# Deferral distances for the SiLU and the gate-up product in the MoE expert loop

A Trainium2 kernel in Tile, reviewed for correctness before it was run.

## The reference

~~~python
import jax, jax.numpy as jnp
from jax import lax
import numpy as np
D_MODEL = 1024
BATCH = 1
SEQ = 256
DEPTH = 2
MLA_HEADS = 6
MLA_NOPE = 64
MLA_ROPE = 32
MLA_V = 64
MLA_Q_RANK = 256
MLA_KV_RANK = 128
ATTN_Q_BLOCK = 128
RET_HEADS = 5
RET_DK = 64
RET_DV = 64
RET_CHUNK = 128
MOBA_HEADS = 5
MOBA_DH = 64
MOBA_BLOCK = 256
MOBA_TOPK = 3
MOBA_Q_CHUNK = 64
ROPE_THETA = 10000.0
LN_EPS = 1e-5
RMS_EPS = 1e-6
D_FF = 2816
N_EXPERTS = 8
TOP_K = 2
D_FF_EXPERT = 3584
DN_ALPHA = (2 * DEPTH) ** 0.25
DN_BETA = (8 * DEPTH) ** -0.25
W_MLA_OUT = MLA_HEADS * MLA_V
W_RET_OUT = RET_HEADS * RET_DV
W_MOBA_OUT = MOBA_HEADS * MOBA_DH
MIX_WIDTH = W_MLA_OUT + W_RET_OUT + W_MOBA_OUT
IN_SIZES = (MLA_Q_RANK, MLA_KV_RANK, MLA_ROPE,
            RET_HEADS * RET_DK, RET_HEADS * RET_DK, RET_HEADS * RET_DV, RET_HEADS * RET_DV,
            MOBA_HEADS * MOBA_DH, MOBA_HEADS * MOBA_DH, MOBA_HEADS * MOBA_DH)
D_IN = sum(IN_SIZES)
N_DENSE = (DEPTH + 1) // 2
N_MOE = DEPTH // 2
kernel_name = "hymba_mla_retnet_moba_deepnorm_moe"
def layer_norm(x, g, b):
    xf = x.astype(jnp.float32)
    mu = jnp.mean(xf, -1, keepdims=True)
    var = jnp.mean(jnp.square(xf - mu), -1, keepdims=True)
    return ((xf - mu) * lax.rsqrt(var + LN_EPS) * g.astype(jnp.float32) + b.astype(jnp.float32)).astype(x.dtype)
def rms_norm(x, g):
    xf = x.astype(jnp.float32)
    y = xf * lax.rsqrt(jnp.mean(jnp.square(xf), -1, keepdims=True) + RMS_EPS)
    return (y * g.astype(jnp.float32)).astype(x.dtype)
def rope_tables(n_pos, dim):
    pos = jnp.arange(n_pos, dtype=jnp.float32)
    inv = ROPE_THETA ** (-jnp.arange(0, dim, 2, dtype=jnp.float32) / dim)
    ang = pos[:, None] * inv[None, :]
    return jnp.cos(ang), jnp.sin(ang)
def apply_rope(x, cos, sin):
    shp = (1, cos.shape[0]) + (1,) * (x.ndim - 3) + (cos.shape[1],)
    c = cos.reshape(shp).astype(x.dtype)
    s = sin.reshape(shp).astype(x.dtype)
    x1, x2 = jnp.split(x, 2, axis=-1)
    return jnp.concatenate([x1 * c - x2 * s, x1 * s + x2 * c], axis=-1)
def mla_attention(c_q, c_kv, k_rope, q_norm_g, kv_norm_g, w_uq, w_ukv, cos, sin):
    B, S, _ = c_q.shape
    H, QB = MLA_HEADS, ATTN_Q_BLOCK
    q = (rms_norm(c_q, q_norm_g) @ w_uq).reshape(B, S, H, MLA_NOPE + MLA_ROPE)
    q_nope = q[..., :MLA_NOPE]
    q_pe = apply_rope(q[..., MLA_NOPE:], cos, sin)
    kv = (rms_norm(c_kv, kv_norm_g) @ w_ukv).reshape(B, S, H, MLA_NOPE + MLA_V)
    k_nope, v = kv[..., :MLA_NOPE], kv[..., MLA_NOPE:]
    k_pe = apply_rope(k_rope, cos, sin)
    scale = (MLA_NOPE + MLA_ROPE) ** -0.5
    nq = S // QB
    qn_blocks = q_nope.reshape(B, nq, QB, H, MLA_NOPE).transpose(1, 0, 2, 3, 4)
    qp_blocks = q_pe.reshape(B, nq, QB, H, MLA_ROPE).transpose(1, 0, 2, 3, 4)
    k_pos = jnp.arange(S)
    def block(args):
        qn, qp, start = args
        s = (jnp.einsum('bqhd,bkhd->bhqk', qn, k_nope)
             + jnp.einsum('bqhd,bkd->bhqk', qp, k_pe)).astype(jnp.float32) * scale
        q_pos = start + jnp.arange(QB)
        s = jnp.where(k_pos[None, :] <= q_pos[:, None], s, -jnp.inf)
        p = jax.nn.softmax(s, axis=-1).astype(v.dtype)
        return jnp.einsum('bhqk,bkhd->bqhd', p, v)
    o = lax.map(block, (qn_blocks, qp_blocks, jnp.arange(nq) * QB))
    return o.transpose(1, 0, 2, 3, 4).reshape(B, S, W_MLA_OUT)
def retention(q, k, v, g, cos, sin):
    B, S, _ = q.shape
    H, C = RET_HEADS, RET_CHUNK
    nc = S // C
    f32 = jnp.float32
    q = apply_rope(q.reshape(B, S, H, RET_DK), cos, sin)
    k = apply_rope(k.reshape(B, S, H, RET_DK), cos, sin) * (RET_DK ** -0.5)
    v = v.reshape(B, S, H, RET_DV)
    log_gamma = jnp.log(1.0 - 2.0 ** (-5.0 - jnp.arange(H, dtype=f32)))
    qc = q.reshape(B, nc, C, H, RET_DK)
    kc = k.reshape(B, nc, C, H, RET_DK)
    vc = v.reshape(B, nc, C, H, RET_DV)
    idx = jnp.arange(C, dtype=f32)
    diff = idx[:, None] - idx[None, :]
    decay_in = jnp.where(diff >= 0, jnp.exp(log_gamma[:, None, None] * jnp.maximum(diff, 0.0)), 0.0)
    intra = jnp.einsum('bnihd,bnjhd->bnhij', qc, kc).astype(f32) * decay_in
    o_intra = jnp.einsum('bnhij,bnjhe->bnihe', intra.astype(v.dtype), vc).astype(f32)
    k_decay = jnp.exp(log_gamma[:, None] * (C - 1.0 - idx))
    kv = jnp.einsum('bnjhd,hj,bnjhe->nbhde', kc.astype(f32), k_decay, vc.astype(f32))
    chunk_decay = jnp.exp(log_gamma * C)[None, :, None, None]
    def step(R, kv_n):
        return R * chunk_decay + kv_n, R
    _, R_prev = lax.scan(step, jnp.zeros((B, H, RET_DK, RET_DV), f32), kv)
    q_decay = jnp.exp(log_gamma[:, None] * (idx + 1.0))
    o_cross = jnp.einsum('bnihd,nbhde,hi->bnihe', qc.astype(f32), R_prev, q_decay)
    o = (o_intra + o_cross).reshape(B, S, H, RET_DV)
    mu = jnp.mean(o, -1, keepdims=True)
    var = jnp.mean(jnp.square(o - mu), -1, keepdims=True)
    o = ((o - mu) * lax.rsqrt(var + RMS_EPS)).reshape(B, S, W_RET_OUT)
    return (jax.nn.silu(g.astype(f32)) * o).astype(q.dtype)
def moba_attention(q, k, v):
    B, S, _ = q.shape
    H, dh, BLK, QC = MOBA_HEADS, MOBA_DH, MOBA_BLOCK, MOBA_Q_CHUNK
    f32 = jnp.float32
    nb = -(-S // BLK)
    Sp = nb * BLK
    pad = Sp - S
    def heads(t):
        t = jnp.pad(t.reshape(B, S, H, dh), ((0, 0), (0, pad), (0, 0), (0, 0)))
        return t.transpose(0, 2, 1, 3)
    q, k, v = heads(q), heads(k), heads(v)
    k_blk = k.reshape(B, H, nb, BLK, dh)
    v_blk = v.reshape(B, H, nb, BLK, dh)
    k_mean = jnp.mean(k_blk.astype(f32), axis=3)
    slopes = 2.0 ** (-8.0 * (jnp.arange(H, dtype=f32) + 1.0) / H)
    n_sel = min(MOBA_TOPK, nb - 1)
    scale = dh ** -0.5
    nqc = Sp // QC
    q_chunks = q.reshape(B, H, nqc, QC, dh).transpose(2, 0, 1, 3, 4)
    bi = jnp.arange(B)[:, None, None, None]
    hi = jnp.arange(H)[None, :, None, None]
    blk_off = jnp.arange(BLK)
    def chunk(args):
        qc, start = args
        blk = start // BLK
        q_pos = start + jnp.arange(QC)
        k_own = lax.dynamic_index_in_dim(k_blk, blk, axis=2, keepdims=False)
        v_own = lax.dynamic_index_in_dim(v_blk, blk, axis=2, keepdims=False)
        own_pos = blk * BLK + blk_off
        s_own = (jnp.einsum('bhqd,bhkd->bhqk', qc, k_own).astype(f32) * scale
                 - slopes[:, None, None] * (q_pos[:, None] - own_pos[None, :]).astype(f32))
        s_own = jnp.where(own_pos[None, :] <= q_pos[:, None], s_own, -jnp.inf)
        if n_sel == 0:
            p = jax.nn.softmax(s_own, axis=-1).astype(v.dtype)
            return jnp.einsum('bhqk,bhkd->bhqd', p, v_own)
        gate = jnp.einsum('bhqd,bhnd->bhqn', qc.astype(f32), k_mean)
        gate = jnp.where(jnp.arange(nb) < blk, gate, -jnp.inf)
        _, sel = lax.top_k(gate, n_sel)
        k_sel = k_blk[bi, hi, sel]
        v_sel = v_blk[bi, hi, sel]
        sel_pos = sel[..., None] * BLK + blk_off
        s_sel = (jnp.einsum('bhqd,bhqnkd->bhqnk', qc, k_sel).astype(f32) * scale
                 - slopes[:, None, None, None] * (q_pos[:, None, None] - sel_pos).astype(f32))
        slot_ok = jnp.arange(n_sel) < blk
        s_sel = jnp.where(slot_ok[:, None], s_sel, -jnp.inf)
        s_all = jnp.concatenate([s_sel.reshape(B, H, QC, n_sel * BLK), s_own], axis=-1)
        p = jax.nn.softmax(s_all, axis=-1).astype(v.dtype)
        p_sel = p[..., :n_sel * BLK].reshape(B, H, QC, n_sel, BLK)
        return (jnp.einsum('bhqnk,bhqnkd->bhqd', p_sel, v_sel)
                + jnp.einsum('bhqk,bhkd->bhqd', p[..., n_sel * BLK:], v_own))
    o = lax.map(chunk, (q_chunks, jnp.arange(nqc) * QC))
    o = o.transpose(1, 0, 3, 2, 4).reshape(B, Sp, W_MOBA_OUT)
    return o[:, :S]
def hybrid_mixer(x, w_in, q_norm_g, kv_norm_g, w_uq, w_ukv, beta_mla, beta_moba, w_o,
                 cos_a, sin_a, cos_b, sin_b):
    h = x @ w_in
    splits = [int(s) for s in np.cumsum(IN_SIZES)[:-1]]
    c_q, c_kv, k_rope, rq, rk, rv, rg, mq, mk, mv = jnp.split(h, splits, axis=-1)
    o_a = rms_norm(mla_attention(c_q, c_kv, k_rope, q_norm_g, kv_norm_g, w_uq, w_ukv, cos_a, sin_a), beta_mla)
    o_b = retention(rq, rk, rv, rg, cos_b, sin_b)
    o_c = rms_norm(moba_attention(mq, mk, mv), beta_moba)
    return jnp.concatenate([o_a, o_b, o_c], axis=-1) @ w_o
def swiglu(x, w_gate, w_up, w_down):
    return (jax.nn.silu(x @ w_gate) * (x @ w_up)) @ w_down
def moe_swiglu(x, w_router, w_gate, w_up, w_down):
    B, S, D = x.shape
    xt = x.reshape(B * S, D)
    logits = (xt @ w_router).astype(jnp.float32)
    top_v, top_i = lax.top_k(logits, TOP_K)
    top_w = jax.nn.softmax(top_v, axis=-1)
    gates = jnp.sum(jax.nn.one_hot(top_i, N_EXPERTS, dtype=jnp.float32) * top_w[..., None], axis=1)
    y = jnp.zeros((B * S, D), jnp.float32)
    for e in range(N_EXPERTS):
        y = y + gates[:, e:e + 1] * swiglu(xt, w_gate[e], w_up[e], w_down[e]).astype(jnp.float32)
    return y.astype(x.dtype).reshape(B, S, D)
def setup_inputs(seed: int = 0) -> dict:
    key = jax.random.key(seed)
    ks = jax.random.split(key, 24)
    f32 = jnp.float32
    nrm = lambda k, shp, s: jax.random.normal(k, shp, f32) * s
    x = jax.random.normal(ks[0], (BATCH, SEQ, D_MODEL), f32)
    col_scale = jnp.concatenate([
        jnp.full((s,), DN_BETA if i in (5, 9) else 1.0, f32) for i, s in enumerate(IN_SIZES)])
    w_in = nrm(ks[1], (DEPTH, D_MODEL, D_IN), D_MODEL ** -0.5) * col_scale
    ukv_scale = jnp.tile(jnp.concatenate([jnp.ones((MLA_NOPE,), f32), jnp.full((MLA_V,), DN_BETA, f32)]), MLA_HEADS)
    return {
        "x": x,
        "ln_emb_g": 1.0 + nrm(ks[2], (D_MODEL,), 0.02),
        "ln_emb_b": nrm(ks[3], (D_MODEL,), 0.02),
        "w_in": w_in,
        "q_norm_g": 1.0 + nrm(ks[4], (DEPTH, MLA_Q_RANK), 0.02),
        "kv_norm_g": 1.0 + nrm(ks[5], (DEPTH, MLA_KV_RANK), 0.02),
        "w_uq": nrm(ks[6], (DEPTH, MLA_Q_RANK, MLA_HEADS * (MLA_NOPE + MLA_ROPE)), MLA_Q_RANK ** -0.5),
        "w_ukv": nrm(ks[7], (DEPTH, MLA_KV_RANK, MLA_HEADS * (MLA_NOPE + MLA_V)), MLA_KV_RANK ** -0.5) * ukv_scale,
        "beta_mla": 1.0 + nrm(ks[8], (DEPTH, W_MLA_OUT), 0.02),
        "beta_moba": 1.0 + nrm(ks[9], (DEPTH, W_MOBA_OUT), 0.02),
        "w_o": nrm(ks[10], (DEPTH, MIX_WIDTH, D_MODEL), MIX_WIDTH ** -0.5 * DN_BETA),
        "ln1_g": 1.0 + nrm(ks[11], (DEPTH, D_MODEL), 0.02),
        "ln1_b": nrm(ks[12], (DEPTH, D_MODEL), 0.02),
        "ffn_w_gate": nrm(ks[13], (N_DENSE, D_MODEL, D_FF), D_MODEL ** -0.5 * DN_BETA),
        "ffn_w_up": nrm(ks[14], (N_DENSE, D_MODEL, D_FF), D_MODEL ** -0.5 * DN_BETA),
        "ffn_w_down": nrm(ks[15], (N_DENSE, D_FF, D_MODEL), D_FF ** -0.5 * DN_BETA),
        "router": nrm(ks[16], (N_MOE, D_MODEL, N_EXPERTS), D_MODEL ** -0.5),
        "exp_w_gate": nrm(ks[17], (N_MOE, N_EXPERTS, D_MODEL, D_FF_EXPERT), D_MODEL ** -0.5 * DN_BETA),
        "exp_w_up": nrm(ks[18], (N_MOE, N_EXPERTS, D_MODEL, D_FF_EXPERT), D_MODEL ** -0.5 * DN_BETA),
        "exp_w_down": nrm(ks[19], (N_MOE, N_EXPERTS, D_FF_EXPERT, D_MODEL), D_FF_EXPERT ** -0.5 * DN_BETA),
        "ln2_g": 1.0 + nrm(ks[20], (DEPTH, D_MODEL), 0.02),
        "ln2_b": nrm(ks[21], (DEPTH, D_MODEL), 0.02),
    }
def reference(x, ln_emb_g, ln_emb_b, w_in, q_norm_g, kv_norm_g, w_uq, w_ukv, beta_mla, beta_moba,
              w_o, ln1_g, ln1_b, ffn_w_gate, ffn_w_up, ffn_w_down, router, exp_w_gate, exp_w_up,
              exp_w_down, ln2_g, ln2_b):
    S = x.shape[1]
    cos_a, sin_a = rope_tables(S, MLA_ROPE)
    cos_b, sin_b = rope_tables(S, RET_DK)
    x = layer_norm(x, ln_emb_g, ln_emb_b)
    for l in range(DEPTH):
        mix = hybrid_mixer(x, w_in[l], q_norm_g[l], kv_norm_g[l], w_uq[l], w_ukv[l],
                           beta_mla[l], beta_moba[l], w_o[l], cos_a, sin_a, cos_b, sin_b)
        x = layer_norm(DN_ALPHA * x + mix, ln1_g[l], ln1_b[l])
        if l % 2 == 0:
            j = l // 2
            f = swiglu(x, ffn_w_gate[j], ffn_w_up[j], ffn_w_down[j])
        else:
            j = l // 2
            f = moe_swiglu(x, router[j], exp_w_gate[j], exp_w_up[j], exp_w_down[j])
        x = layer_norm(DN_ALPHA * x + f, ln2_g[l], ln2_b[l])
    return x
_drawn_inputs = setup_inputs
def setup_inputs(seed=0):
    import zlib
    import numpy as np
    out = dict(_drawn_inputs(seed))
    spreads = {}
    factors = {'q_norm_g': 8.0, 'kv_norm_g': 6.28, 'beta_mla': 8.0, 'beta_moba': 8.0}
    for name, (base, spread) in spreads.items():
        noise = np.random.default_rng([zlib.crc32(name.encode()), seed]).standard_normal(out[name].shape)
        drawn = base * np.exp(spread * noise) if base else spread * noise
        out[name] = __import__('jax').numpy.asarray(drawn.astype(out[name].dtype))
    for name, factor in factors.items():
        out[name] = (out[name] * factor).astype(out[name].dtype)
    return out
~~~

## The kernel before

This version read memory that it had not written, or went out of bounds:

~~~text
RuntimeError: Attempt to read data for sbuf tensor hh_5044 (id: 782) accessed memory that's potentially conflicting with
  - hh_4966 (line 570, id: 762)
~~~

Parts that the change does not touch are left out, as marked.

~~~python
import math
from contextlib import ExitStack
import numpy as np
import concourse.bass as bass
import concourse.tile as tile
from concourse import mybir
from concourse._compat import with_exitstack
F32 = mybir.dt.float32
F32R = mybir.dt.float32r
BF16 = mybir.dt.bfloat16
AF = mybir.ActivationFunctionType
ALU = mybir.AluOpType
AX = mybir.AxisListType
PS = bass.MemoryType.PSUM
P = 128
D = 1024
S = 256
KD = D // P
DEPTH = 2
HA, HB, HC = 6, 5, 5
NOPE, ROPE, DV = 64, 32, 64
D_FF = 2816
NE = 8
FE = 3584
ALPHA = (2 * DEPTH) ** 0.25
LN_EPS = 1e-5
RMS_EPS = 1e-6
NEG = -1.0e30
SPL = 5
WR = (0, 0, 0, 0, 4)
EARLY = 12
WT = (3, 4)
START = (False, True, False, True)
R1, R2 = (0, 1), (0, 5)
WF = 6
HBUF = 3
NEXT = (True, False, True, False)
R3 = (0, 7)
WS = (8,3)
FENT = ((0, None, 2), (1, None, SPL))
ORDER = (0, 0, 0, 0, 1, 1, 1, 1, 1, 0, 0, 2)
LAST = (7, 6)
POOL_LO = ()
SILU_N, MULT_N, HT_N, FOLD_N = 5, 5, 4, 2
W_A = 416
W_R = 320
GU_CH = D_FF // 256
FM = FE // 512
IN_A = 0
IN_QK = IN_A + 8 * W_A
IN_QK4 = IN_QK + 8 * 512
IN_MV = IN_QK4 + 8 * 128
IN_RQ = IN_MV + 8 * W_R
IN_RK = IN_RQ + 8 * W_R
IN_RV = IN_RK + 8 * W_R
IN_RG = IN_RV + 8 * W_R
IN_ALL = IN_RG + 8 * W_R
C_MA = 0
C_AL = C_MA + 256
C_DE = C_AL + HC * 256
C_CS = C_DE + HB * 256
C_CB = C_CS + 256
C_SB = C_CB + 2 * 64
C_ALL = C_SB + 2 * 64
M_ID = 0
M_IO = M_ID + 128
M_E8 = M_IO + 128
M_UT = M_E8 + 8
M_ON = M_UT + 128
M_ALL = M_ON + 128
V_Q = 0
V_KV = V_Q + 2 * 2
V_BE = V_KV + 2
V_CA = V_BE + 2 * 8
V_SA = V_CA + 2 * 32
V_ALL = V_SA + 2 * 32
@with_exitstack
def trunk(ctx: ExitStack, tc: tile.TileContext, x, consts, mconsts, vecs, lnrows, w_in, w_uq, w_ukv, w_o,
          ffn_gu, ffn_dn, router, e_gate, e_up, e_down, out):
    nc = tc.nc
    cpool = ctx.enter_context(tc.tile_pool(name="cpool", bufs=1))
    raws = ctx.enter_context(tc.tile_pool(name="raws", bufs=ORDER.count(0)))
    spl = ctx.enter_context(tc.tile_pool(name="spl", bufs=SPL))
    small = ctx.enter_context(tc.tile_pool(name="small", bufs=3))
    acc = ctx.enter_context(tc.tile_pool(name="acc", bufs=4, space=PS))
    wps = ctx.enter_context(tc.tile_pool(name="wps", bufs=4, space=PS))
    def bank(pool, name):
        return pool.tile([P, 512], F32, tag="acc" if pool is acc else "wps", name=name)
    mc = cpool.tile([P, M_UT], F32, name="mc")
    vec = cpool.tile([P, V_ALL], F32, name="vec")
    mhalf = cpool.tile([P, 8], F32, name="mhalf")
    nc.vector.memset(mhalf, -0.5)
    ident = mc[:, M_ID:M_ID + 128]
    utb = cpool.tile([P, P], BF16, name="utb")
    onb = cpool.tile([P, P], BF16, name="onb")
    def load(t, src, eng=None):
        (eng or nc.sync).dma_start(t, src)
        return t
    def chunk(src, n, cut=2048, pools=(raws, raws), parts=1):
        segs = []
        def fetch(pool, tag, a, b, w, **kw):
            t = pool.tile([P, w], F32, tag=tag, name="raw", **kw)
            c = (b - a) // parts
            from_, o = (src, a) if len(src.shape) == 2 else (src[a // 2048], a % 2048)
            for i in range(parts):
                nc.sync.dma_start(t[:, i * c:(i + 1) * c], from_[:, o + i * c:o + (i + 1) * c])
            segs.append((a, b, t))
        for (a, b), pool in zip(((0, cut), (cut, n)) if n > cut else ((0, n),), pools):
            if isinstance(pool, tuple):
                fetch(*pool, a, b, 2048, bufs=3)
            else:
                fetch(pool, "raw", a, b, 2048)
        def cols(o, w):
            for a, b, t in segs:
                if a <= o < b:
                    return t[:, o - a:o - a + w]
        return cols
    plan = []
    last = [None, None]
    def after(*ins):
        st = ExitStack()
        for i in ins:
            st.enter_context(tc.issue_after(i.ins))
        return st
    def split(src, n, lo_eng=None):
        hi = spl.tile([P, 1024], F32R, tag="whi", name="whi")
        lo = spl.tile([P, 1024], F32R, tag="wlo", name="wlo")
        ins, eng = plan.pop(0) if plan else ((), lo_eng)
        with after(*ins):
            last[0] = nc.scalar.copy(hi[:, :n], src)
            last[1] = (eng or nc.vector).tensor_tensor(lo[:, :n], src, hi.bitcast(F32)[:, :n], ALU.subtract)
        return hi, lo
    def hold_splits(*steps):
        plan.clear()
        for ins, eng, n in steps:
            plan.extend([(ins, eng)] * n)
    def mm3(o, ahi, alo, bhi, blo, start, stop):
        nc.tensor.matmul(o, ahi, bhi, start=start, stop=False)
        nc.tensor.matmul(o, ahi, blo, start=False, stop=False)
        return nc.tensor.matmul(o, alo, bhi, start=False, stop=stop)
    def transpose(o, src):
        nc.tensor.transpose(o, src, ident)
    def rpow(o, src, n):
        nc.gpsimd.tensor_tensor(o, src, mhalf[:, :n], ALU.pow)
    def ln_half(r, n, s):
        if n == 0:
            nc.gpsimd.tensor_scalar(s[:, 2:3], s[:, 0:1], -1.0 / 512, None, ALU.mult)
        jk = wps.tile([P, 512], F32, tag="wps", name="jk")
        nc.scalar.activation(jk, r[:, n * 512:(n + 1) * 512], AF.Square, bias=s[:, 2:3], accum_out=s[:, 3 + n:4 + n])
    def ln_sum(r, src, ps, s, scale=ALPHA, halves=(0, 1)):
        for n in halves:
            cs = slice(n * 512, (n + 1) * 512)
            nc.vector.scalar_tensor_tensor(r[:, cs], src[:, cs], scale, ps[n], ALU.mult, ALU.add, accum_out=s[:, n:n + 1])
            ln_half(r, n, s)
    def ln_stats(s):
        nc.vector.tensor_scalar(s[:, 5:6], s[:, 0:1], s[:, 1:2], -1.0 / D, ALU.add, ALU.mult)
        nc.vector.tensor_scalar(s[:, 6:7], s[:, 1:2], s[:, 0:1], 1.0 / D, ALU.subtract, ALU.mult)
        nc.gpsimd.tensor_tensor(s[:, 6:7], s[:, 6:7], s[:, 6:7], ALU.mult)
        nc.gpsimd.tensor_scalar(s[:, 7:8], s[:, 3:4], 1.0 / D, LN_EPS, ALU.mult, ALU.add)
        nc.gpsimd.tensor_tensor(s[:, 7:8], s[:, 7:8], s[:, 6:7], ALU.subtract)
    def ln_norm(r, s, gb, t, o, pool=False):
        g, b = gb
        nc.vector.scalar_tensor_tensor(t, r, s[:, 5:6], g, ALU.add, ALU.mult)
        nc.gpsimd.tensor_scalar(s[:, 8:9], s[:, 4:5], 1.0 / D, s[:, 7:8], ALU.mult, ALU.add)
        pw = nc.gpsimd.tensor_tensor(s[:, 9:10], s[:, 8:9], mhalf[:, :1], ALU.pow)
        for n in range(2):
            cs = slice(n * 512, (n + 1) * 512)
            if pool:
                nc.scalar.activation(t[:, cs], t[:, cs], AF.Copy, scale=s[:, 9:10])
                nm = nc.gpsimd.tensor_tensor(o[:, cs], t[:, cs], b[:, cs], ALU.add)
            else:
                nm = nc.vector.scalar_tensor_tensor(o[:, cs], t[:, cs], s[:, 9:10], b[:, cs], ALU.mult, ALU.add)
        return pw, nm
    def keep_warm(b, rhs, n, lhs=ident):
        for i in range(n):
            nc.tensor.matmul(b[:, 0:256], lhs, rhs[:, 0:256], start=True, stop=True)
    def to_T(src, rhs=None, n=0):
        pts = [bank(wps, "pt") for _ in range(2)]
        keep_warm(pts[0], rhs, n)
        for q, pt in enumerate(pts):
            for j in range(4):
                transpose(pt[:, j * P:(j + 1) * P], src[:, (4 * q + j) * P:(4 * q + j + 1) * P])
        return pts
    def split_T(pts, tt, xhi, xlo, *wait):
# ... lines 185 to 192 left out
    def mixer(l, pool, poolb, cst, xhi, xlo, xres, raw, rest):
# ... lines 194 to 234 left out
        cn = pool.tile([P, 2, 416], F32, tag="cn", name="cn")
        kp = pool.tile([P, 2, 128], F32, tag="kp", name="kp")
        nc.gpsimd.memset(kp, 0.0)
        def post_A(tt, ps):
            ss = small.tile([P, 2], F32, tag="ss", name="ss")
            jk = pool.tile([P, D], BF16, tag="oa", name="jk")
            nc.scalar.activation(jk[:, 0:256], ps[:, 0:256], AF.Square, accum_out=ss[:, 0:1])
            nc.scalar.activation(jk[:, 256:384], ps[:, 256:384], AF.Square, accum_out=ss[:, 1:2])
            ms = small.tile([P, 2], F32, tag="ms", name="ms")
            nc.vector.tensor_scalar(ms[:, 0:1], ss[:, 0:1], 1.0 / 256, RMS_EPS, ALU.mult, ALU.add)
            nc.vector.tensor_scalar(ms[:, 1:2], ss[:, 1:2], 1.0 / 128, RMS_EPS, ALU.mult, ALU.add)
            rs = small.tile([P, 2], F32, tag="rs2", name="rs2")
# ... lines 247 to 251 left out
            t1 = small.tile([P, 32], F32, tag="kr1", name="kr1", bufs=1)
            t2 = small.tile([P, 32], F32, tag="kr2", name="kr2", bufs=1)
# ... lines 254 to 259 left out
        mqk = pool.tile([P, 5, 256], F32, tag="mqk", name="mqk")
        mk4 = pool.tile([64, 256], F32, tag="mk4", name="mk4")
# ... lines 262 to 272 left out
        if l == 0:
            load(cst, consts)
            load(mc[:, M_IO:], mconsts[:, M_IO:M_UT])
            uo = load(pool.tile([P, 2, P], F32, tag="oa", name="uo"), mconsts[:, M_UT:])
# ... lines 277 to 279 left out
        mv = pool.tile([P, 2, W_R], F32, tag="mv_", name="mv_")
# ... lines 281 to 283 left out
        cT = [pool.tile([P, 3, 256], F32R, tag="cqT" + x, name="cT") for x in "hl"]
# ... lines 285 to 299 left out
        kT = poolb.tile([P, HA, 256], F32, tag="kT", name="kT")
        nc.scalar.copy(kT[64:128, :, :], b2[64:128, 256:512].unsqueeze(1).to_broadcast([64, HA, 256]))
        qT = poolb.tile([P, HA, 256], F32, tag="qT", name="qT")
# ... lines 303 to 318 left out
        va = pool.tile([P, 2, 384], F32, tag="va", name="va")
# ... lines 320 to 331 left out
        def softmax_head(h, qT_, kT_, vt, tab, scale, og):
# ... lines 333 to 335 left out
            sm = pool.tile([P, 384], F32, tag="sm", name="sm", bufs=HBUF)
            pr = pool.tile([P, 384], F32, tag="pr", name="pr", bufs=HBUF)
            mx = small.tile([P, 2], F32, tag="mx", name="mx")
            nb = small.tile([P, 2], F32, tag="nb", name="nb")
            su = small.tile([P, 2], F32, tag="su", name="su")
            ri = small.tile([P, 2], F32, tag="ri", name="ri")
# ... lines 342 to 353 left out
            pT = pool.tile([P, 384], F32, tag="pTs", name="pTs", bufs=HBUF)
# ... lines 355 to 360 left out
        mix = [cpool.tile([P, D], F32, tag="r", name="mix", bufs=2) for _ in range(2)]
        def rms_group(og, W, moff):
            for tt in range(2):
                ov = og[:, tt].rearrange("p h d -> p (h d)")
                ss = small.tile([P, 1], F32, tag="ssg", name="ssg")
                jk = pool.tile([P, 384], F32, tag="sm", name="jk", bufs=HBUF)
                nc.scalar.activation(jk[:, :W], ov, AF.Square, accum_out=ss)
                ms = small.tile([P, 1], F32, tag="msg", name="msg")
                nc.vector.tensor_scalar(ms, ss, 1.0 / W, RMS_EPS, ALU.mult, ALU.add)
                rs = small.tile([P, 1], F32, tag="rsg", name="rsg")
# ... lines 371 to 381 left out
        rqk = pool.tile([P, 2, 640], F32, tag="uq", name="rqk")
        def rope(tt, ps, off):
# ... lines 384 to 386 left out
            t12 = pool.tile([P, 2, 5, 64], F32, tag="cn", name="rt", bufs=1)
# ... lines 388 to 397 left out
        oc = pool.tile([P, 2, HC, 64], F32, tag="oc", name="oc")
# ... lines 399 to 401 left out
        oa = pool.tile([P, 2, HA, 64], F32, tag="oa", name="oa")
# ... lines 403 to 405 left out
        rT = pool.tile([P, 5, 256], F32, tag="mqk", name="rT")
        rk4 = pool.tile([64, 256], F32, tag="mk4", name="rk4")
# ... lines 408 to 420 left out
        rv = pool.tile([P, 2, W_R], F32, tag="mv_", name="rv")
        proj_tok(IN_RV, W_R, lambda tt, ps: nc.scalar.copy(rv[:, tt, :], ps[:, :W_R]), kq=3)
        rg = pool.tile([P, 2, W_R], F32, tag="cqTh", name="rg")
# ... lines 424 to 427 left out
        ob_ = pool.tile([P, 2, HB, 64], F32, tag="oc", name="ob_")
        gmv = pool.tile([P, 2, HB, 2], F32, tag="gmv", name="gmv")
        for h in range(HB):
# ... lines 431 to 433 left out
            pT = pool.tile([P, 384], F32, tag="pTs", name="pTs", bufs=HBUF)
# ... lines 435 to 438 left out
            for tt in range(2):
                st = small.tile([P, 6], F32, tag="gst", name="gst", bufs=2)
                nc.vector.bn_stats(st, ob_[:, tt, h, :])
                nc.vector.bn_aggr(gmv[:, tt, h, :], st)
        for tt in range(2):
            ve = small.tile([P, 5], F32, tag="gve", name="gve")
            nc.vector.tensor_scalar_add(ve, gmv[:, tt, :, 1], RMS_EPS)
            rs = small.tile([P, 5], F32, tag="grs", name="grs")
# ... lines 447 to 452 left out
    def mixer_out(l, pool, mix, xres):
        qs = [slice(tt * P, (tt + 1) * P) for tt in range(2)]
        mhi = pool.tile([P, KD, S], F32R, tag="qT", name="mhi")
        mlo = pool.tile([P, KD, S], F32R, tag="kT", name="mlo")
# ... lines 457 to 483 left out
    def residual(ob, xres):
        o = []
        for tt in range(2):
            r = cpool.tile([P, D], F32, tag="r", name="r", bufs=2)
            sums = small.tile([P, 10], F32, tag="sums", name="sums")
# ... lines 489 to 491 left out
    def ffn(pool, xhi, xlo, xres, nxt):
        hts = [[None, None] for _ in range(2)]
        def hh_t(x, j):
            if hts[x][j // 11] is None:
                hts[x][j // 11] = pool.tile([P, 11, S], F32R, tag="h%s%d" % (("hi", "lo")[x], j // 11), name="ht")
            return hts[x][j // 11][:, j % 11, :]
        ob = [[bank(acc, "fo") for _ in range(2)] for _ in range(2)]
        def gu(c):
# ... lines 500 to 512 left out
            for j in range(2):
                sg = pool.tile([P, 256], F32, tag="sg", name="sg", bufs=2)
                nc.scalar.activation(sg, bs[j][:, 0:256], AF.Silu)
                hh = pool.tile([P, 256], F32, tag="hh", name="hh", bufs=2)
# ... lines 517 to 543 left out
        def then(tt, n):
            if n == 0:
                r = cpool.tile([P, D], F32, tag="r", name="r", bufs=2)
                sums = small.tile([P, 10], F32, tag="sums", name="sums")
# ... lines 548 to 555 left out
    def moe(pool, raws2, raws3, r, gb, rw):
# ... lines 557 to 566 left out
        def sm8(name, n=NE, dt=F32):
            return pool.tile([P, 2, n], dt, tag=name, name=name)
        def hh_t():
            return pool.tile([P, 512], F32, tag="hh", name="hh", bufs=2)
# ... lines 571 to 573 left out
        lint = pool.tile([P, NE], mybir.dt.int32, tag="lint", name="lint")
        posds = []
        fold = pool.tile([P, P], F32R, tag="fold", name="fold")
# ... lines 577 to 582 left out
        for tt in range(2):
# ... lines 584 to 596 left out
            lts = pool.tile([NE, P], F32, tag=("pm", "pTm")[tt], name="lts")
# ... lines 598 to 600 left out
            lg = pool.tile([P, NE], F32, tag="lg", name="lg", bufs=2)
# ... lines 602 to 607 left out
        for tt in range(2):
            lg = lgs[tt]
            def top(src, v, nm):
                nc.vector.tensor_reduce(v[:, tt], src, AX.X, ALU.max)
                eq = pool.tile([P, NE], F32, tag=nm + "e", name="eq", bufs=2)
                nc.vector.scalar_tensor_tensor(eq, src, v[:, tt], e8, ALU.is_equal, ALU.mult)
                m = pool.tile([P, 1], F32, tag=nm + "m", name="m", bufs=2)
# ... lines 615 to 618 left out
            l2 = pool.tile([P, NE], F32, tag="l2", name="l2", bufs=2)
# ... lines 620 to 634 left out
        def gather(pr):
            pm = pool.tile([P, 2, 256], F32R, tag="pm", name="pm")
# ... lines 637 to 640 left out
            if pr == 0:
                hold_splits(((), None, 2), ((pw,), nc.gpsimd, 2), ((i1, pw), nc.gpsimd, 1), ((i1, ip), None, 4))
            xgs = [pool.tile([P, KD, P, 2], F32R, tag="xg", name="xg", bufs=3) for j in range(2)]
            def part(k2):
                for hl, src in enumerate((xth, xtl)):
                    b = bank(acc, "gx")
                    for kk in range(2):
                        k = 2 * k2 + kk
                        for tt in range(2):
                            nc.tensor.matmul(b[:, kk * 256:(kk + 1) * 256], src[:, tt, k * P:(k + 1) * P], pm[:, tt, :],
                                             start=(kk == 0 and tt == 0), stop=(kk == 1 and tt == 1))
                    bv = b.rearrange("p (a b) -> p a b", b=256)
                    for j in range(2):
                        o = xgs[j][:, 2 * k2:2 * k2 + 2, :, hl]
                        if j == 0:
                            nc.vector.tensor_copy(o, bv[:, :, 0:P])
                        else:
                            nc.scalar.copy(o, bv[:, :, P:256])
            return pm, xgs, part
        def counts():
            cmax = pool.tile([P, 1], F32, tag="cmax", name="cmax")
            nc.vector.tensor_reduce(cmax, pc[:, 16:24], AX.X, ALU.max)
            cint = pool.tile([P, 1], mybir.dt.int32, tag="cint", name="cint")
            nc.vector.tensor_copy(cint, cmax)
            return cint
        def weights():
            dv, ex, w0, w1, gt = sm8("dv", 1), sm8("ex", 1), sm8("w0", 1), sm8("w1", 1), sm8("gt")
            nc.vector.tensor_tensor(dv, v1, v0, ALU.subtract)
            nc.scalar.activation(ex, dv, AF.Exp)
            nc.vector.tensor_scalar_add(w0, ex, 1.0)
            nc.vector.reciprocal(w0, w0)
            nc.vector.tensor_tensor(w1, ex, w0, ALU.mult)
            nc.vector.tensor_tensor(gates, s0, w0.to_broadcast([P, 2, NE]), ALU.mult)
            nc.vector.tensor_tensor(gt, s1, w1.to_broadcast([P, 2, NE]), ALU.mult)
            nc.vector.tensor_tensor(gates, gates, gt, ALU.add)
            lf, posd = sm8("s1"), sm8("gt")
            for tt in range(2):
                nc.vector.tensor_scalar(lf[:, tt], pc[:, 16:24], 64.5, 64.0, ALU.is_le, ALU.mult)
                nc.vector.memset(lf[:, tt, 0:1], 0.0)
            nc.vector.tensor_copy(lint, lf[:, 0])
            nc.vector.tensor_tensor(posd, posm, lf, ALU.add)
            posds.append(posd)
        def gather2(pr, pm, xgs):
            gs = pool.tile([P, 2], F32, tag="gs", name="gs")
            pT = pool.tile([P, 2, 2, P], F32R, tag="pTm", name="pTm")
            for j in range(2):
                for tt in range(2):
                    nc.vector.tensor_scalar(pm[:, tt, j * P + 64:(j + 1) * P], iota[:, 64:P],
                                            posds[0][:, tt, 2 * pr + j:2 * pr + j + 1], None, ALU.is_equal)
            pmf = pm.bitcast(F32)
            for j in range(2):
                b = bank(acc, "gsb")
                for tt in range(2):
                    nc.tensor.matmul(b[:, 256:264], pmf[:, tt, j * P:(j + 1) * P], gates[:, tt, :], start=(tt == 0), stop=False)
                for tt in range(2):
                    nc.tensor.matmul(b[:, tt * P:(tt + 1) * P], pmf[:, tt, j * P:(j + 1) * P], ident, start=False, stop=(tt == 1))
                nc.vector.tensor_copy(gs[:, j:j + 1], b[:, 256 + 2 * pr + j:257 + 2 * pr + j])
                nc.scalar.copy(pT[:, j, :, :], b[:, 0:256].rearrange("p (a b) -> p a b", b=P))
            return [(gs[:, j:j + 1], pT[:, j]) for j in range(2)]
        nsplit = [0]
        later = []
        def defer(n, fn):
            later.append([n, fn])
        def msplit(src):
            i_ = nsplit[0]
            nsplit[0] += 1
            pool_lo = i_ % 12 in POOL_LO
            t = split(src, 1024, nc.gpsimd if pool_lo else nc.vector)
            if not pool_lo:
                dve[0] = last[1]
            for q in list(later):
                q[0] -= 1
                if q[0] == 0:
                    later.remove(q)
                    q[1]()
            return t
        dve = [None]
        few = [None] * NE
        def load_few(e):
            few[e] = nc.tensor.value_load(lint[0:1, e:e + 1], min_val=0, max_val=64)
        def either(e, heavy, light):
            if few[e] is None:
                return heavy()
            with tc.If(few[e] == 0) as cmp:
                heavy()
            with cmp.Else():
                light()
        def fold_in(b, fl):
            if fl:
                nc.tensor.matmul(b, fold, fl[0], start=False, stop=True, skip_group_check=True)
        def gate_up(e, m, xg, part=None, mid=None):
            hh = hh_t()
            bs = [bank(wps, "eg") for _ in range(2)]
            dyn = few[e] is not None
            if part:
                part(0)
            fls = [[], []]
            def copy_for_fold(g):
                with after(last[0]):
                    fls[g].append(pool.tile([P, 512], F32R, tag="fl", name="fl"))
                    nc.scalar.copy(fls[g][0], bs[g])
            for g, w in enumerate((e_gate, e_up)):
                raw = mchunk(w[e, m], 2 if g == 1 and (e, m) == LAST else 1)
                sp = []
                def four(q):
                    for k in (0, 2, 4, 6)[2 * q:2 * q + 2]:
                        if part and g == 0 and k < 6:
                            part(k // 2 + 1)
                        sp.append(msplit(raw(k * 512, 1024)))
                def heavy(ks=range(KD)):
                    for k in ks:
                        cs = slice(k % 2 * 512, k % 2 * 512 + 512)
                        mm3(bs[g], xg[:, k, :, 0], xg[:, k, :, 1], sp[k // 2][0][:, cs], sp[k // 2][1][:, cs], k == 0, k == 7)
                def light():
                    for k in range(KD):
                        if g == 1 and k == 6:
                            fold_in(bs[0], fls[0])
                        cs = slice(k % 2 * 512, k % 2 * 512 + 512)
                        x2 = xg[:, k, 0:64, :].rearrange("p a b -> p (a b)")
                        nc.tensor.matmul(bs[g], x2, sp[k // 2][0][:, cs], start=(k == 0), stop=False)
                        nc.tensor.matmul(bs[g], x2, sp[k // 2][1][:, cs], start=False, stop=(k == 7))
                if dyn:
                    four(0)
                    four(1)
                    either(e, heavy, light)
                else:
                    for q in range(2):
                        four(q)
                        heavy(range(4 * q, 4 * q + 4))
                if dyn:
                    if g == 0 or (e, m) != LAST:
                        defer(FOLD_N, lambda g=g: copy_for_fold(g))
                    else:
                        copy_for_fold(g)
                if g == 0:
                    if mid:
                        mid()
                    def silu():
                        with after(last[0]):
                            nc.scalar.activation(hh, bs[0], AF.Silu)
                    defer(SILU_N, silu)
            def mult():
                with after(dve[0]):
                    nc.vector.tensor_tensor(hh, bs[1], hh, ALU.mult)
            if e == 0 and m == 0:
                mult()
            elif (e, m) != LAST:
                defer(MULT_N, mult)
            return hh, (lambda: fold_in(bs[1], fls[1])), mult
        def turn(hh, n, o=0):
            b = bank(acc, "ht")
            for j in range(4):
                transpose(b[:, j * P:(j + 1) * P], hh[:, j * P:(j + 1) * P])
            ht = wk[:, o:o + 1024].rearrange("p (a b c) -> p a b c", b=2, c=P)
            def halves():
                bv = b.rearrange("p (a b) -> p a b", b=P)
                with after(last[0]):
                    nc.scalar.copy(ht[:, :, 0], bv)
                with after(dve[0]):
                    nc.vector.tensor_tensor(ht[:, :, 1], bv, ht[:, :, 0].bitcast(F32), ALU.subtract)
            if n:
                defer(n, halves)
            else:
                halves()
            return ht
        def down(e, m, ht, yb, fold_up=None, fe=None, hook=None):
            raw = mchunk(e_down[e, m], 2 if e == NE - 1 and m >= FM - 2 else 1)
            sp = []
            def heavy(js=range(4)):
                for j in js:
                    for n in range(2):
                        cs = slice(n * 512, n * 512 + 512)
                        mm3(yb[n], ht[:, j, 0], ht[:, j, 1], sp[j][0][:, cs], sp[j][1][:, cs], m == 0 and j == 0, m == FM - 1 and j == 3)
            def light():
                for j in range(4):
                    if j == 3 and fold_up and fe == e:
                        fold_up()
                    h2 = ht[:, j].rearrange("p a b -> p (a b)")[:, 0:256:2]
                    for n in range(2):
                        for i in range(2):
                            nc.tensor.matmul(yb[n], h2, sp[j][i][:, n * 512:n * 512 + 512],
                                             start=(m == 0 and j == 0 and i == 0), stop=(m == FM - 1 and j == 3 and i == 1))
            if few[e] is not None:
                sp.extend(msplit(raw(j * D, D)) for j in range(4))
                either(e, heavy, light)
            else:
                for q in range(2):
                    sp.extend(msplit(raw(j * D, D)) for j in (2 * q, 2 * q + 1))
                    heavy((2 * q, 2 * q + 1))
            if fold_up and fe != e and few[fe] is not None:
                with tc.If(few[fe] != 0):
                    fold_up()
            if hook:
                hook()
        def scaled(yb, gs, swap):
            ys_ = []
            for n in range(2):
                o = 1024 * (n if swap else 1 - n)
                yh, yl = [wk[:, o + 512 * i:o + 512 + 512 * i] for i in range(2)]
                nc.scalar.activation(yh, yb[n], AF.Copy, scale=gs)
                nc.vector.scalar_tensor_tensor(yl, yb[n], gs, yh.bitcast(F32), ALU.mult, ALU.subtract)
                ys_.append((yh, yl))
            return ys_
        def scatter(e, ys_, pT):
            for n in range(2):
                for tt in range(2):
                    b = bank(acc, "sc")
                    nc.tensor.matmul(b, pT[:, tt, :], ys_[n][0], start=True, stop=False)
                    nc.tensor.matmul(b, pT[:, tt, :], ys_[n][1], start=False, stop=True)
                    if e == NE - 1:
                        ln_sum(ya[tt], ya[tt], {n: b}, fsums[tt], 1.0, (n,))
                    else:
                        cs = slice(n * 512, (n + 1) * 512)
                        nc.vector.tensor_tensor(ya[tt][:, cs], ya[tt][:, cs], b, ALU.add)
        def ln_rows_bc2():
            o = pool.tile([P, 2, D], F32, tag="xg", name="gb", bufs=3)
            rows = pool.tile([1, 2, D], F32, tag="xg", name="row", bufs=3)
            for n in range(2):
                load(rows[:, n], lnrows[8 + n:9 + n, :])
                nc.gpsimd.partition_broadcast(o[:, n], rows[:, n])
            return [o[:, n] for n in range(2)]
        def overflow():
            cnt = nc.values_load(cint[0:1, 0:1], min_val=0, max_val=S)
            with tc.If(cnt > P):
                wf = raws3.tile([P, 2048], F32, tag="raw", name="wf")
                with tc.For_i(0, NE) as e:
                    pc2 = pool.tile([P, 2, 1], F32, tag="pc2", name="pc2")
                    nc.vector.tensor_copy(pc2, posm[:, :, bass.ds(e, 1)])
                    gc2 = pool.tile([P, 2, 1], F32, tag="gc2", name="gc2")
                    nc.vector.tensor_copy(gc2, gates[:, :, bass.ds(e, 1)])
                    nc.vector.tensor_scalar_add(pc2, pc2, -float(P))
                    pmT = pool.tile([P, 2, 2, P], F32, tag="pm", name="pm2")
                    pm, pT = pmT[:, 0], pmT[:, 1]
                    for tt in range(2):
                        nc.vector.tensor_scalar(pm[:, tt, :], iota, pc2[:, tt, :], None, ALU.is_equal)
                    gs = pool.tile([P, 2], F32, tag="gs2", name="gs2")
                    b = bank(wps, "gsb2")
                    for tt in range(2):
                        nc.tensor.matmul(b[:, 256:257], pm[:, tt, :], gc2[:, tt, :], start=(tt == 0), stop=False)
                    for tt in range(2):
                        nc.tensor.matmul(b[:, tt * P:(tt + 1) * P], pm[:, tt, :], ident, start=False, stop=(tt == 1))
                    nc.vector.tensor_copy(gs[:, 0:1], b[:, 256:257])
                    nc.vector.tensor_copy(pT.rearrange("p a b -> p (a b)"), b[:, 0:256])
                    xg2 = wf[:, 1024:2048].rearrange("p (a b) -> p a b", b=P)
                    for q in range(2):
                        b = bank(wps, "gx2")
                        n = 0
                        for j in range(4):
                            k = 4 * q + j
                            for tt in range(2):
                                for src in (xth, xtl):
                                    nc.tensor.matmul(b[:, j * P:(j + 1) * P], src.bitcast(F32)[:, tt, k * P:(k + 1) * P],
                                                     pm[:, tt, :], start=(n == 0), stop=(n == 15))
                                    n += 1
                        nc.vector.tensor_copy(xg2[:, 4 * q:4 * q + 4, :].rearrange("p a b -> p (a b)"), b)
                    y2 = [bank(acc, "y2") for _ in range(2)]
                    for m in range(FM):
                        hh = hh_t()
                        for g, w in enumerate((e_gate, e_up)):
                            raw = chunk(w[bass.ds(e, 1), m].rearrange("o h p c -> (o h) p c"), 4096)
                            b = bank(wps, "eg2")
                            for k in range(KD):
                                nc.tensor.matmul(b, xg2[:, k, :], raw(k * 512, 512), start=(k == 0), stop=(k == 7))
                            if g == 0:
                                nc.scalar.activation(hh, b, AF.Silu)
                            else:
                                nc.vector.tensor_tensor(hh, b, hh, ALU.mult)
                        b = bank(wps, "ht2")
                        for j in range(4):
                            transpose(b[:, j * P:(j + 1) * P], hh[:, j * P:(j + 1) * P])
                        ht = wf[:, 0:512].rearrange("p (a b) -> p a b", b=P)
                        nc.vector.tensor_copy(ht, b.rearrange("p (a b) -> p a b", b=P))
                        raw = chunk(e_down[bass.ds(e, 1), m].rearrange("o h p c -> (o h) p c"), 4096)
                        for j in range(4):
                            for n in range(2):
                                nc.tensor.matmul(y2[n], ht[:, j, :], raw(j * D + n * 512, 512),
                                                 start=(m == 0 and j == 0), stop=(m == FM - 1 and j == 3))
                    for n in range(2):
                        yf = wf[:, 512:1024]
                        nc.vector.tensor_scalar_mul(yf, y2[n], gs[:, 0:1])
                        for tt in range(2):
                            b = bank(wps, "sc2")
                            nc.tensor.matmul(b, pT[:, tt, :], yf, start=True, stop=True)
                            cs = slice(n * 512, (n + 1) * 512)
                            nc.vector.tensor_tensor(ya[tt][:, cs], ya[tt][:, cs], b, ALU.add)
                for tt in range(2):
                    for n in range(2):
                        nc.vector.tensor_reduce(fsums[tt][:, n:n + 1], ya[tt][:, n * 512:(n + 1) * 512], AX.X, ALU.add)
# ... lines 929 to 932 left out
        fsums = [small.tile([P, 10], F32, tag="sums", name="sums") for _ in range(2)]
# ... lines 934 to 944 left out
        for e in range(NE):
            pr = e // 2
            for m in range(FM):
                def mid():
# ... lines 949 to 954 left out
                    if prev is not None:
                        ht[0] = turn(prev[2], HT_N)
                hh, fold_up, mult = gate_up(e, m, half[pr][1][e % 2], half[0][2] if e == 0 and m == 0 else None, mid)
                if e == 0 and m == 0:
# ... lines 959 to 986 left out
    x3p = ctx.enter_context(tc.tile_pool(name="x3p", bufs=3))
    def x3(dt, name, shape=(P, KD, S)):
        return x3p.tile(list(shape), dt, tag="x3", name=name)
# ... lines 990 to 992 left out
    with tc.tile_pool(name="pre", bufs=1, reuse_waits="tile") as pre:
        cst = pre.tile([P, C_ALL], F32, name="cst")
# ... lines 995 to 998 left out
        class Enter:
            def __init__(self, gb):
                self.gb, self.xres, self.pts = gb, [], []
            def norm(self, r):
                ln_stats(r[1])
                tt = len(self.xres)
                xr = pre.tile([P, D], F32, tag="xr%d" % tt, name="xr")
# ... lines 1006 to 1020 left out
        def start(mp):
            z = mp.tile([P, 256], F32, tag="mk4", name="z")
            nc.gpsimd.memset(z, 0.0)
            keep_warm(bank(wps, "kw"), z, WS[0], z[:, 0:P])
            xin = [cpool.tile([P, D], F32, tag="r", name="r", bufs=2) for _ in range(2)]
# ... lines 1026 to 1034 left out
            def stats(tt):
                st = small.tile([P, 2, 6], F32, tag="xst", name="xst", bufs=2)
                mv = small.tile([P, 4], F32, tag="xmv", name="xmv", bufs=2)
# ... lines 1038 to 1043 left out
            def norm(tt, mv):
                xr = pre.tile([P, D], F32, tag="xr%d" % tt, name="xr")
# ... lines 1046 to 1068 left out
        for l in range(DEPTH):
            with tc.tile_pool(name="mixb%d" % l, bufs=1, reuse_waits="tile") as mpb:
              with tc.tile_pool(name="mix%d" % l, bufs=1, reuse_waits="tile") as mp:
# ... lines 1072 to 1081 left out
            if l == 0:
                with tc.tile_pool(name="ffn", bufs=1, reuse_waits="tile") as fp:
# ... lines 1084 to 1091 left out
    rw = load(cpool.tile([P, KD, NE], F32, tag="rw", name="rw"), router, nc.gpsimd)
    with tc.tile_pool(name="moe", bufs=1, reuse_waits="tile") as mp, tc.tile_pool(name="raws3", bufs=ORDER.count(2), reuse_waits="tile") as raws3, \
            tc.tile_pool(name="raws2", bufs=ORDER.count(1), reuse_waits="tile") as raws2:
# ... lines 1095 to 1182 left out
def kernel(**inputs):
# ... lines 1184 to 1187 left out
    for name, a in _layout({k: np.asarray(v) for k, v in inputs.items()}).items():
        a = np.ascontiguousarray(a)
        arrays["in_" + name] = a
        args.append(nc.dram_tensor("in_" + name, a.shape, mybir.dt.from_np(a.dtype), kind="ExternalInput").ap())
    args.append(nc.dram_tensor("out_0", (1, S, D), F32, kind="ExternalOutput").ap())
# ... lines 1193 to 1197 left out
~~~

## The change

The expert loop does not emit its SiLU and its gate-times-up product at once. It parks them in `later` and emits them a set number of weight splits afterwards, so that ScalarE and VectorE do the splits first. The change sets both base distances to 4 splits and adds one split when the expert has the runtime light/heavy branch (`dyn`). Expert 0, which has no branch, then gets its SiLU emitted by the end of the up-projection splits. Branching experts keep the distance of 5 that their fold step needs.

~~~diff
--- before.py
+++ after.py
@@ -40,9 +40,9 @@
 FENT = ((0, None, 2), (1, None, SPL))
 ORDER = (0, 0, 0, 0, 1, 1, 1, 1, 1, 0, 0, 2)
 LAST = (7, 6)
 POOL_LO = ()
-SILU_N, MULT_N, HT_N, FOLD_N = 5, 5, 4, 2
+SILU_N, MULT_N, HT_N, FOLD_N = 4, 4, 4, 2
 W_A = 416
 W_R = 320
 GU_CH = D_FF // 256
 FM = FE // 512
@@ -777,16 +777,16 @@
                         mid()
                     def silu():
                         with after(last[0]):
                             nc.scalar.activation(hh, bs[0], AF.Silu)
-                    defer(SILU_N, silu)
+                    defer(SILU_N + dyn, silu)
             def mult():
                 with after(dve[0]):
                     nc.vector.tensor_tensor(hh, bs[1], hh, ALU.mult)
             if e == 0 and m == 0:
                 mult()
             elif (e, m) != LAST:
-                defer(MULT_N, mult)
+                defer(MULT_N + dyn, mult)
             return hh, (lambda: fold_in(bs[1], fls[1])), mult
         def turn(hh, n, o=0):
             b = bank(acc, "ht")
             for j in range(4):
~~~

## The check

The check is the build for the chip, then a run in the instruction-level simulator with its race detector on. The run must end, and the outputs must be finite and agree with the reference within bounds. The ways it can end:

A. it passes
B. a data race: two accesses to the same memory (SBUF, PSUM or DRAM) that nothing orders, a PSUM bank conflict among them
C. a semaphore race: a wait that different increments can meet, or an increment or clear that is not ordered with a wait and can change what the wait sees
D. deadlock or hang: instructions wait on each other for ever, whether the build finds the cycle, the simulator stops, or the run times out
E. NaN or inf turns up in an output or on the way
F. wrong values: finite, but they differ from the reference by more than the check allows
G. a read of memory that was never written or still holds another tile's data, or an access out of bounds
H. the build refuses the kernel: no space, an operand or instruction that the hardware rules do not allow, or a check of the builder such as low-precision accumulation
I. the chip stops the program with an error

## The review, before the run

**Counting.** `msplit` decrements every entry of `later` after its split and fires those that reach 0. A step has 4 splits for gate (g=0), 4 for up (g=1), and 4 in `down`. The visible deferrals imply the order gate_up(current), then down(previous). `mid` runs between the gate splits and `defer(SILU_N + dyn, silu)`.

**Old failure.** At e=0, m=0 the code calls `mult()` inline after the 4 up splits. With distance 5 the SiLU still had one split to wait. `nc.vector.tensor_tensor(hh, bs[1], hh, ALU.mult)` therefore read `hh` before its first write, in a slot that an earlier `hh` had held. This matches the message.

**Expert 0, new.** `memset(lf[:, tt, 0:1], 0.0)` shows that expert 0 is meant always to be heavy, so `few[0]` should stay None and `dyn` is False.
- m=0: the SiLU fires inside the 4th up split, before the last `heavy` and before the inline `mult()`. Its input `bs[0]` is complete, since all gate matmuls are already emitted. Safe.
- m≥1: the SiLU fires at up split 4 and the product at split 4 of `down`. The next `turn` is 4 splits later, in `mid`. Safe. No fold exists here, because `fls` stays empty, so nothing has to come between.

**Branching experts (distance 5).**
- The gate fold is emitted in the up `light()` at k == 6, after all 4 up splits. A SiLU at distance 4 would precede it; at 5 it fires in split 1 of `down`, after the If. Correct.
- `fold_up` is emitted in `down` after its 4 splits, either in `light()` or in the trailing `tc.If(few[fe] != 0)`. The product at distance 5 fires in split 1 of the next gate, after the fold and 3 splits before `turn`. Correct.
- `copy_for_fold` (FOLD_N = 2) fires at up split 2 for g=0 and down split 2 for g=1. Both are before `fold_in` tests `if fl`. The two `fl` tiles share one slot, and each is read before the next is written.

**Expert 0 to 1.** The product for (0,6) fires in down(0,5), before `turn` in gate_up(1,0). In down(0,6) `few[0]` is None and fe is 1, so the trailing If folds (1,0); its product follows one split later.

**Slots and banks.** `hh` has 2 buffers. `turn` of step i is emitted before the SiLU of step i+1, so step i+2 can take the slot. `wps` has 4 banks against 2 per step, and both are released by the product. `halves` (HT_N = 4) and the SiLU can fire in the same split; `halves` was queued first and touches other tiles.

**Deadlock.** The `after(last[0])` and `after(dve[0])` edges point to splits already emitted. With SPL = 5, split n waits for the matmuls of split n−5. None of those matmuls needs the parked SiLU or product of the current step. No cycle.

**Types and numerics.** `SILU_N + dyn` is int plus bool. Only emission order changes. The fold adds the low-part row through F32R, where the rounding is negligible.

**Least trusted place.** At LAST = (7, 6) the product is not deferred; the left-out caller code calls it. The SiLU there still needs 5 splits, so it fires in split 1 of down(7,5). If the caller called `mult` before that `down`, this would be the same unwritten read. However, `fold_up` is handed to `down`, which emits it at the end of that call, and the product must follow the fold. A correct caller therefore calls `mult` after the splits and the fold of down(7,5), when the SiLU exists. The inline `copy_for_fold` at LAST fits that order too.

The old version had already been built and reached the simulator, so the If structure and slot plan are accepted in nearly this form.

A 0.75, B 0.03, C 0.01, D 0.04, E 0.02, F 0.05, G 0.07, H 0.02, I 0.01

Forecast: A.

## The result

The version passed the check. It also gave the right result on a Trainium2 chip.

## Why

The run passed, and the result on the chip was right too. The earlier version stopped on a refused read of an `hh` tile. The change moves only trips where `few[e]` is None. With `dyn` true, `SILU_N + dyn` and `MULT_N + dyn` are still 5, as before. So the refused read went away through the trips without a branch.

**Expert 0, first step.** The SiLU is deferred after the four gate splits, and the up half has four splits. At distance 5 one split was still missing when this line ran inline:

`if e == 0 and m == 0: mult()`

The product then read `hh` before `nc.scalar.activation(hh, bs[0], AF.Silu)` was emitted. Tile can order only the accesses it is given, in the order it is given them. At distance 4 the SiLU is emitted inside the fourth up split. `bs[0]` is complete by then, because the gate half's `heavy` calls come earlier in the code. The product then depends on the SiLU through `hh`.

**Expert 0, later steps.** The review's order is gate_up of this step, then `down` of the previous one; the call of `down` itself is in lines left out. In that order the SiLU falls on up split 4 and the product on split 4 of `down`. The `turn` in the next `mid` follows four gate splits later. `halves`, with `HT_N` 4, fires on the same split as the SiLU, is first in `later`, and touches `ht`, not `hh`.

**Experts with a branch.** Here the fold sets the lower limit. In the up half, `four(0)` and `four(1)` emit all four splits before `either(e, heavy, light)`, and `light` adds the gate fold:

`if g == 1 and k == 6: fold_in(bs[0], fls[0])`

At distance 5 the SiLU comes after this If. The product comes after `fold_up`, which `down` emits after its own four splits. `copy_for_fold` fires on the second split after its half, or at once in the up half of `LAST`, so `fls` is filled before `if fl` is tested.

**The slip that was near.** Lowering both constants to 4 without `+ dyn` would cure expert 0 and harm the others. The SiLU would be emitted on up split 4, before the If that folds into `bs[0]`. The product would be emitted on `down` split 4, before `fold_up`. In a light branch both would lack what the fold adds, by the layout of `x2` the product of the low part of `xg`: finite numbers, but less exact. Whether the check would notice is not known. Not run.

**Slots.** `hh` has two buffers and `wps` four banks, with two banks per step. Each step's product is emitted before the second next step asks for its slot, so the parked work holds nothing that a later step needs first.

**Not settled.** The message names two tiles. By the printed line marks, line 570 is the `hh_t` of `moe`. Which trips the two tiles belong to cannot be counted from the printed code, and the first step's `hh` is the first that the expert loop makes. The read before the write is certain from the code; that it is the very pair in the message is not. Nor do the runs show which experts took the light branch. At `LAST` the call of `mult` is in lines left out, so its place after the fold cannot be read from the printed code.

## On a chip

The fold adds with `start=False` into a bank whose group was already closed, so on the chip it relies on the written-bits still being set; the Trainium skill's page "PSUM — Partial Sum Buffer" says that the last-matmul flag has no observable effect and that the bits stay set until the next first-matmul flag over that bank and quadrant. The right result on the chip agrees with it as far as a light branch was taken, which nothing printed shows.

## The review in hindsight

The forecast was right. The step that decided it was the count per kind of expert: "A SiLU at distance 4 would precede it; at 5 it fires in split 1 of `down`, after the If." It showed why the branching experts must keep the distance of 5, and the review made the same count for the product and `fold_up`.

One claim is made without a count. On the old failure the review says that the slot was one "that an earlier `hh` had held" and that "This matches the message." Step e=0, m=0 makes the first `hh` of the expert loop, and the message names a line-570 tile as holder. Nothing was counted to tie the two tile numbers to trips. The early read itself is proved by four splits against a distance of 5, and the forecast did not depend on the match.

## What to carry to other kernels

When work is parked and emitted after a count of later calls, trace for each kind of trip where the count runs out, and compare that place with the first reader and with the last writer of its inputs. A distance can be too long for one path, where an inline consumer reads first, and too short for another, where a later step still adds to the input. Tile orders accesses as the code emits them, so a consumer emitted before its producer is not repaired by it.
